# A change to a kernel

A Trainium2 kernel in raw Bass. Each change is traced through the code before it is run; then its result is given, and at the end why.

## The inputs

From the reference program:

~~~python
D_MODEL = 1024
BATCH = 1
SEQ = 512
DEPTH = 1
N_META = 16
EPS = 1e-6
ATT_HEADS = 8
ATT_HEAD_DIM = 64
ATT_WIDTH = ATT_HEADS * ATT_HEAD_DIM
Q_BLOCK = 128
HGRN_HEADS = 8
HGRN_K = 128
HGRN_V = 128
HGRN_KEY_WIDTH = HGRN_HEADS * HGRN_K
HGRN_WIDTH = HGRN_HEADS * HGRN_V
HGRN_CHUNK = 64
N_GROUPS = 4
EXPERTS_PER_GROUP = 8
N_EXPERTS = N_GROUPS * EXPERTS_PER_GROUP
TOP_K = 2
EXPERT_FF = 512
MOE_BLOCK = 128
IN_SIZES = (ATT_WIDTH, ATT_WIDTH, ATT_WIDTH, ATT_HEADS, HGRN_KEY_WIDTH, HGRN_KEY_WIDTH, HGRN_WIDTH, HGRN_WIDTH, D_MODEL, D_MODEL)
IN_WIDTH = sum(IN_SIZES)
D_FF = 2816
FOURIER_GROUPS = 8
FOURIER_GROUP_DIM = 64
D_FOURIER = FOURIER_GROUPS * FOURIER_GROUP_DIM
D_SCONV = 512
SCONV_WIDTH = 3
DN_HEADS = 4
DN_HEAD_DIM = 128
D_DN = DN_HEADS * DN_HEAD_DIM
DN_CONV_WIDTH = 3
CHUNK = 64
N_BRANCH = 3
PROJ_SIZES = (D_FOURIER, 3 * D_SCONV, 3 * D_DN, D_DN, 2 * DN_HEADS, 2 * DN_HEADS, N_BRANCH * D_MODEL)
_drawn_inputs = setup_inputs
def setup_inputs(seed=0):
    out = dict(first_inputs(seed))
    for name, value in second_inputs(seed + 1).items():
        if name != "x":
            out[name + "_2"] = value
    return out
def setup_inputs(seed=0):
    import zlib
    import numpy as np
    out = dict(_drawn_inputs(seed))
    spreads = {}
    factors = {'hgrn_norm_w': 3.416, 'b_router_group': 6.093, 'b_router_expert': 4.662, 'dn_norm_2': 3.91}
    for name, (base, spread) in spreads.items():
        noise = np.random.default_rng([zlib.crc32(name.encode()), seed]).standard_normal(out[name].shape)
        drawn = base * np.exp(spread * noise) if base else spread * noise
        out[name] = jnp.asarray(drawn.astype(out[name].dtype))
    for name, factor in factors.items():
        out[name] = (out[name] * factor).astype(out[name].dtype)
    return out
~~~

## The kernel

This version passes the check below. Parts that the changes do not touch are left out, as marked.

~~~python
from contextlib import ExitStack
import numpy as np
import concourse.bass as bass
from concourse import mybir
F32 = mybir.dt.float32
F32R = mybir.dt.float32r
I32 = mybir.dt.int32
U32 = mybir.dt.uint32
ALU = mybir.AluOpType
ACT = mybir.ActivationFunctionType
AX = mybir.AxisListType.X
MUL, ADD, SUB, MAX = ALU.mult, ALU.add, ALU.subtract, ALU.max
D, NM, S, L = 1024, 16, 512, 528
HF = 264
FF, NE, EFF = 2816, 32, 512
CAP = 64
NOV = 16
NBLK = NE + NOV
C2, NC2 = 88, 6
LF, FOLD = L // 2 + 1, ((0, 88), (88, 176), (176, 265))
EPS = 1e-6
SLOT = 2048
NSLOT = 4
BIG = 1e30
SETS = {"log": "natural_log_exp_and_others", "exp": "exp_and_others", "sigmoid": "sigmoid_and_others",
        "silu": "silu_and_others"}
HOLDS = {ACT.Ln: ("log",), ACT.Exp: ("log", "exp"), ACT.Tanh: ("exp", "sigmoid", "silu"), ACT.Sigmoid: ("sigmoid",),
         ACT.Silu: ("silu",)}
VECW = {"mix": 8, "lb": 16, "hn": 1, "ffn": 8, "fin": 8, "g": 48, "sc": 12, "dc": 36, "dn": 1, "fb": 1, "al": 8,
        "dt": 8, "rb": 36}
CONW = {"id": 128, "u": 128, "ui": 128, "li": 128, "tri": 128, "mf": 128, "mb": 128, "lv": 7 * 64, "rst": L, "io": 64,
        "tok": 4}
def offsets(widths):
    at, n = {}, 0
    for name, w in widths.items():
        at[name] = n
        n += w
    return at, n
VEC, NVEC = offsets(VECW)
CON, NCON = offsets(CONW)
def constants():
    c = np.zeros((128, NCON), np.float32)
    p = np.arange(128)[:, None]
    f = np.arange(128)[None, :]
    def put(k, a):
        c[:a.shape[0], CON[k]:CON[k] + a.shape[1]] = a
    put("id", (p == f) * 1.0)
    put("u", (p < f) * 1.0)
    put("ui", (p <= f) * 1.0)
    put("li", (p >= f) * 1.0)
    put("tri", np.where(f <= p, 0.0, -BIG))
    put("mf", np.where(p <= f, 0.0, -BIG))
    put("mb", np.where(p >= f, 0.0, -BIG))
    for n in range(7):
        h = 64 >> n
        j = np.arange(64)
        t = j // h * 2 * h + h + j % h
        put_at = CON["lv"] + 64 * n
        c[:, put_at:put_at + 64] = (p // (2 * h) == t[None] // (2 * h)) & (p % (2 * h) < h)
    r = np.ones((128, L), np.float32)
# ... lines 61 to 67 stand in the diff
        m = (p // (2 * b) == f // (2 * b)) & (p % (2 * b) < b) & (f % (2 * b) >= b)
        lv2[:, 0, n] = m
        lv2[:, 1, n] = m.T
    k = np.outer(np.arange(LF), np.arange(LF)) % L
    dft = np.stack([np.cos(2 * np.pi * k / L), -np.sin(2 * np.pi * k / L)]) / np.sqrt(L * 64.0)
    dft[0, LF - 1] /= 2
    full = np.zeros((len(FOLD), 128, 2, LF), np.float32)
    for n, (r0, r1) in enumerate(FOLD):
        full[n, :r1 - r0] = dft[:, r0:r1].transpose(1, 0, 2)
    k = np.outer(np.arange(64), np.arange(64)) % 64
    small = np.zeros((128, 256), np.float32)
    for g in range(2):
        small[64 * g:64 * g + 64, 64 * g:64 * g + 64] = np.cos(2 * np.pi * k / 64)
        small[64 * g:64 * g + 64, 128 + 64 * g:192 + 64 * g] = np.sin(2 * np.pi * k / 64)
    return {"con": c, "lv2": np.ascontiguousarray(lv2[:, :, :, :C2]).reshape(128, -1), "dft": full.reshape(len(FOLD), 128, 2 * LF), "dfs": small}
class Sig:
    def __init__(self, sem, base, engine):
        self.sem, self.base, self.n, self.engine = sem, base, 0, engine
    def next(self):
        self.n += 1
        return self.sem
    def landing(self):
        self.n += 16
        return self.sem
    def at(self, n):
        return self.sem, self.base + n
    def last(self):
        return self.sem, self.base + self.n
class Signals:
    def __init__(self, nc):
        self.nc, self.idle, self.open, self.count = nc, {}, [], 0
    def take(self, engine, name):
        idle = self.idle.setdefault(engine, [])
        if idle:
            sem, base = idle.pop(0)
        else:
            self.count += 1
            sem, base = self.nc.alloc_semaphore(f"{engine}_{name}{self.count}"), 0
        s = Sig(sem, base, engine)
        self.open.append(s)
        return s
    def pe(self, name):
        return self.take("pe", name)
    def dve(self, name):
        return self.take("dve", name)
    def act(self, name):
        return self.take("act", name)
    def pool(self, name):
        return self.take("pool", name)
    def dma(self, name):
        return self.take("dma", name)
    def pdma(self, name):
# ... lines 120 to 128 left out
        self.P, self.V, self.A, self.G, self.SP = nc.tensor, nc.vector, nc.scalar, nc.gpsimd, nc.sync
        self.sig = Signals(nc)
        self.ps = nc.alloc_psum_tensor("ps", [128, 8, 512], F32).ap()
# ... lines 132 to 153 left out
        at = -(-self.nc.sbuf_base // 32) * 32
        x = st.enter_context(self.nc.sbuf_tensor(name, shape, F32)).ap() if st else self.sb(name, shape)
        return x, self.nc.alloc_sbuf_tensor_at(name + "r", shape, F32R, offset=at).ap()
    def at(self, name, shape, offset, dt=F32):
        return self.nc.alloc_sbuf_tensor_at(name, shape, dt, offset=offset).ap()
# ... lines 159 to 179 left out
    def pair(self, n=3):
# ... lines 181 to 263 left out
        sig = k.sig
# ... lines 265 to 318 left out
        k.V.scalar_tensor_tensor(out=out[:, m, self.r0:L], in0=x[:, m, self.r0:L], scalar=w[m],
                                 in1=k.rb[:, 0:self.n], op0=MUL, op1=MUL).then_inc(self.scaled.next(), 1)
# ... lines 321 to 330 left out
        sig = k.sig
# ... lines 332 to 342 left out
        k.V.scalar_tensor_tensor(out=self.lo[:, m, c], in0=k.hT[:, m, c], scalar=self.gains[m],
                                 in1=self.hi[:, m, c].bitcast(F32), op0=MUL, op1=SUB).then_inc(self.parts.low.next(), 1)
# ... lines 345 to 375 left out
        self.k, self.place, self.size, self.before = k, [], [], {}
# ... lines 377 to 403 left out
        self.before[i] = j
# ... lines 405 to 418 left out
        V, h = self.k.V, h.bitcast(F32)
# ... lines 420 to 474 left out
        sig = k.sig
# ... lines 476 to 628 left out
        k, V = self.k, self.k.V
# ... lines 630 to 669 left out
        k, V, i = self.k, self.k.V, p % 2
# ... lines 671 to 676 left out
    def pool(self):
        k, G = self.k, self.k.G
        G.wait_ge(*self.gate_dve.at(5))
        for p in range(4):
            if p >= 2:
                G.wait_ge(*self.value.at(8 * (p - 1)))
            G.dma_start(self.ka[64:65, p % 2], self.fx[2 * p:2 * p + 2, 2, :]).then_inc(self.c_row[p % 2].landing(), 16)
# ... lines 684 to 687 left out
        sig = k.sig
# ... lines 689 to 730 left out
        k, V = self.k, self.k.V
# ... lines 732 to 738 left out
        V.scalar_tensor_tensor(out=k.hT[:, m, NM:L], in0=self.gt[:, m % 2, :], scalar=1.0,
                               in1=k.ps[:, self.bank["prod", m], :], op0=ADD, op1=MUL).then_inc(self.mixed.next(), 1)
# ... lines 741 to 754 left out
        self.k, self.oh, self.branch, self.ahead = k, oh, branch, ahead
# ... lines 756 to 764 left out
        sig = k.sig
# ... lines 766 to 780 left out
        self.np = self.nr = 0
# ... lines 782 to 798 left out
    def pool(self):
        G = self.k.G
        G.memset(self.Kl, 0.0).then_inc(self.zero.next(), 1)
        G.memset(self.sc, 0.0).then_inc(self.zero.next(), 1)
# ... lines 803 to 983 left out
        k, V = self.k, self.k.V
# ... lines 985 to 1014 left out
        k, V, W, i = self.k, self.k.V, self.W, h % 2
# ... lines 1016 to 1041 left out
        k, V, i = self.k, self.k.V, h % 2
# ... lines 1043 to 1093 left out
        k, V, i, i3 = self.k, self.k.V, h % 2, h % 3
# ... lines 1095 to 1116 left out
        self.k, self.oh, self.oh_at, self.gt, self.nrm, self.W = k, oh, oh_at, gt, nrm, W
# ... lines 1118 to 1120 left out
        sig = k.sig
# ... lines 1122 to 1182 left out
        k, V, W = self.k, self.k.V, self.W
# ... lines 1184 to 1209 left out
    def pool(self):
        k, G = self.k, self.k.G
        G.wait_ge(*self.po.low.at(8))
        G.dma_start(self.oh, k.spill1[:, :, NM:L]).then_inc(self.back.landing(), 16)
# ... lines 1214 to 1237 left out
        oh = st.enter_context(k.nc.sbuf_tensor("oh", [128, 8, S], F32)).ap()
# ... lines 1239 to 1241 left out
            rec = Hgrn(k, st2, oh, branch, W, part, W2)
            k.spill1 = k.nc.dram_tensor("hspill1", [128, 8, L], F32, kind="Internal").ap()
            k.spilled = k.sig.pdma("spilled")
            k.G.dma_start(k.spill1, k.hT).then_inc(k.spilled.landing(), 16)
            rec.pool()
            rec.sp()
            for w, n in (("w_oh", 8), ("w_o", 4)):
                for m in range(n):
                    for x in range(2):
                        W2.load(k.a[w][m, :, 1024 * x:1024 * x + 1024])
            rec.pe()
            rec.act()
            rec.dve()
            k.join(*rec.sigs, k.spilled)
            k.sig.close(loads + W2.sigs)
        norm = Norm(k, NM, True)
        mix = MixOut(k, st, oh, oh_at, branch.gt, norm, W2)
        mix.pe()
        mix.act()
        mix.dve()
        mix.pool()
        k.join(*mix.sigs)
        k.sig.close(loads + norm.sigs + [mix.gained, mix.logits, mix.lg_out])
    return mix, [s.last() for s in mix.sigs]
class Route:
    def __init__(self, k, st, mix, nxt):
        self.k, self.mix, self.norm, self.nxt = k, mix, mix.nrm, nxt
        sb = lambda name, shape, dt=F32: st.enter_context(k.nc.sbuf_tensor(name, shape, dt)).ap()
        self.lg, self.oh = sb("lg", [128, 4, 36]), sb("roh", [128, 2, 4, 32])
        self.ee, self.e2, self.pre = sb("ree", [128, 4, 32]), sb("re2", [128, 4, 32]), sb("rpre", [128, 4, 32])
        self.g4, self.s = sb("rg4", [128, 3, 16]), sb("rs", [128, 16, 8])
        self.nb, self.io = sb("rnb", [128, 3, 32]), sb("rio", [128, 64])
        self.gate = sb("gate", [128, 2, 4])
        self.R, self.B, self.G = sb("rR", [128, 8, 64]), sb("rB", [128, 8, NBLK]), sb("rG", [128, 8, NBLK])
        self.tokens, self.pair, self.gates = sb("rtok", [64, NBLK]), sb("rpair", [128, NE // 2]), sb("rgates", [128, NBLK])
        self.row, self.rt = sb("rrow", [128, S]), sb("rroot", [128, 4])
        self.idx, self.ov = sb("idx", [64, NBLK], U32), k.at("ov", [1, 1 + NOV], 229280, I32)
        self.ovf = sb("rovf", [1, NOV])
        self.lgT, self.ac = sb("lgT", [36, S]), sb("eact", [128, 2, 512])
        self.lgT2 = k.sq[0:36, 0, 0:S]
        self.cmp = self.lgT[0:1, 0:32 * NOV].rearrange("p (n e) -> p n e", n=NOV)
        self.xT, self.hT = sb("exT", [128, 2, 8, 64]), sb("ehT", [128, 2, 4, 64])
        sb("rpad", [128, (mix.oh_at - k.nc.sbuf_base) // 4])
        self.raw, self.xg = mix.oh, sb("xg", [128, 4, D])
        self.sent = k.uT.rearrange("p a c -> p (a c)")[:, 0:4 * D].rearrange("p (i d) -> p i d", i=4)
        sig = k.sig
        self.lturn, self.rturn, self.tturn = sig.pe("lturn"), sig.pe("rturn"), sig.pe("rootturn")
        self.rank, self.pick = sig.pe("rank"), sig.pe("pick")
        self.lg_out, self.rooted = mix.lg_out, sig.act("rooted")
        self.gexp, self.vexp, self.rowed = (sig.act(n) for n in ("gexp", "vexp", "row"))
        self.biased, self.gdiff, self.vdiff, self.both = (sig.dve(n) for n in ("biased", "gdiff", "vdiff", "both"))
        self.summed = sig.dve("rsummed")
        self.step, self.ranked, self.placed = sig.dve("step"), sig.dve("ranked"), sig.dve("placed")
# ... lines 1295 to 1300 stand in the diff
        self.row_pe(0)
        self.bank["lturn"] = b = k.pair()
        P.wait_ge(*self.norm.root.at(1))
        for i in range(4):
            ins = k.mm(k.ps[:, b + 1, i:i + 1], k.rb[0:1, 128 * i:128 * i + 128], k.ones[0:1, 0:1], True, True)
        ins.then_inc(self.tturn.next(), 1)
        P.wait_ge(*self.lg_out.at(2))
        for i in range(4):
            for h, lgT in enumerate((self.lgT, self.lgT2)):
                ins = k.mm(k.ps[:, b, 36 * i:36 * i + 36], lgT[:, 128 * i:128 * i + 128], k.ident[0:36, 0:36], h == 0, h == 1)
        ins.then_inc(self.lturn.next(), 1)
        k.give((b, b + 1), self.biased.at(1), self.rooted.at(1))
        for i in range(1, 4):
            self.row_pe(i)
        P.wait_ge(*self.both.at(1))
        self.bank["rank"] = b = k.pair()
        flat = lambda x: x.rearrange("p a e -> p (a e)")
        k.mm(k.ps[:, b, 0:128], k.con["u"], flat(self.e2), True, False)
        P.wait_ge(*self.summed.at(4))
        k.mm(k.ps[:, b, 32:128], k.ones, flat(self.pre[:, 0:3, :]), False, True)
        ins = k.mm(k.ps[:, b + 1, 0:32], k.ones, self.pre[:, 3, :], True, True)
        ins.then_inc(self.rank.next(), 1)
        k.give((b, b + 1), self.ranked.at(1))
        P.wait_ge(*self.placed.at(1))
        self.bank["pick"] = b = k.pair()
        for j in range(8):
            ins = k.mm(k.ps[0:64, b, 0:NBLK], self.R[:, j, :], self.B[:, j, :], j == 0, j == 7)
        ins.then_inc(self.pick.next(), 1)
        for h in range(2):
            for j in range(8):
                k.mm(k.ps[64 * h:64 * h + 64, b + 1, NBLK:NBLK + NE // 2], self.R[:, j, :], self.B[:, j, h:NE:2], j == 0, j == 7)
        P.wait_ge(*self.spread.at(1))
        for h in range(2):
            for j in range(8):
                ins = k.mm(k.ps[64 * h:64 * h + 64, b + 1, 0:NBLK], self.R[:, j, :], self.G[:, j, :], j == 0, j == 7)
        ins.then_inc(self.pick.next(), 1)
        k.give((b, b + 1), self.given.at(3))
    def row_pe(self, i):
        k = self.k
        self.bank["row", i] = b = k.pair()
        for x in range(8):
            ins = k.tr(k.ps[:, b + x // 4, 128 * (x % 4):128 * (x % 4) + 128],
                       self.raw[:, x, 128 * i:128 * i + 128])
        ins.then_inc(self.rturn.next(), 1)
        k.give((b, b + 1), self.rowed.at(2 * i + 2))
    def row_act(self, i):
        A, ps, b = self.k.A, self.k.ps, self.bank["row", i]
        A.wait_ge(*self.rturn.at(i + 1))
        for j in range(2):
            A.activation(self.sent[:, i, 512 * j:512 * j + 512], ps[:, b + j, :], ACT.Copy, scale=self.rt[:, i:i + 1]).then_inc(
                self.rowed.next(), 1)
    def act(self):
        k, A = self.k, self.k.A
        self.norm.root_act()
        A.wait_ge(*self.tturn.at(1))
        A.copy(self.rt, k.ps[:, self.bank["lturn"] + 1, 0:4]).then_inc(self.rooted.next(), 1)
        A.wait_ge(*self.rooted.at(1))
        self.row_act(0)
        gd = self.g4[:, 2, :]
        k.table(ACT.Exp)
        A.wait_ge(*self.gdiff.at(1))
        A.activation(gd, gd, ACT.Exp).then_inc(self.gexp.next(), 1)
        self.row_act(1)
        self.row_act(2)
        v2 = self.s[:, 5, 0:4]
        A.wait_ge(*self.vdiff.at(1))
        A.activation(v2, v2, ACT.Exp).then_inc(self.vexp.next(), 1)
        self.row_act(3)
    def pool(self):
        k, G = self.k, self.k.G
        G.dma_start(k.hT[:, :, 0:NM], k.a["m2T"]).then_inc(k.ld_m2.landing(), 16)
# ... lines 1372 to 1377 stand in the diff
        V.tensor_tensor(eq, eq, w, MUL).then_inc(s.next(), 1)
        V.wait_ge(*s.last())
        V.tensor_reduce(m, eq, AX, MAX).then_inc(s.next(), 1)
        V.wait_ge(*s.last())
        V.tensor_tensor(out, eq, m.unsqueeze(2).to_broadcast(list(eq.shape)), ALU.is_equal).then_inc(s.next(), 1)
    def dve(self):
        k, V, mix, iota = self.k, self.k.V, self.mix, self.k.con["io"]
        for j in range(8):
            V.tensor_scalar(self.row[:, 64 * j:64 * j + 64], iota, 64.0 * j, None, ADD)
        V.tensor_scalar(self.io, iota, -1.0, 64.0, MUL, ADD).then_inc(self.step.next(), 1)
        V.wait_ge(*self.norm.root.at(1))
        for h, lgT in enumerate((self.lgT, self.lgT2)):
            V.wait_ge(*mix.logits.at(7 + h))
            p = slice(64 * h, 64 * h + 36)
            V.tensor_tensor(lgT, k.ps[p, mix.lg_bank, :], k.rb[p, 0:S], MUL).then_inc(self.lg_out.next(), 1)
        self.choose_dve()
        self.place_dve()
    def choose_dve(self):
        k, V, s = self.k, self.k.V, self.step
        lg, oh, ee, e2, down, iota = self.lg, self.oh, self.ee, self.e2, self.io, k.con["io"]
        V.wait_ge(*self.lturn.at(1))
        V.tensor_tensor(lg, k.ps[:, self.bank["lturn"], 0:144].rearrange("p (a c) -> p a c", a=4),
                        k.vec["rb"].unsqueeze(1).to_broadcast([128, 4, 36]), ADD).then_inc(self.biased.next(), 1)
        gl = lg[:, :, 0:4]
        gm, gsum, pg = (self.s[:, j, 0:4] for j in range(3))
        v1, v2 = self.s[:, 4, 0:4], self.s[:, 5, 0:4]
        up = lambda x, n: x.unsqueeze(2).to_broadcast([128, 4, n])
        row = lambda x, n: x[:, 0:n].unsqueeze(1).to_broadcast([128, 4, n])
        g1, gx, gd = (self.g4[:, j, :].rearrange("p (a c) -> p a c", a=4) for j in range(3))
        V.wait_ge(*self.biased.at(1))
        V.tensor_reduce(gm, gl, AX, MAX).then_inc(s.next(), 1)
        V.wait_ge(*s.last())
        V.tensor_tensor(gd, gl, up(gm, 4), SUB).then_inc(self.gdiff.next(), 1)
        V.tensor_tensor(gx, gl, up(gm, 4), ALU.is_equal).then_inc(s.next(), 1)
        self.first_dve(g1, gx, row(down, 4))
        V.wait_ge(*self.gexp.at(1))
        V.tensor_reduce(gsum, gd, AX, ADD).then_inc(s.next(), 1)
        V.wait_ge(*s.last())
        V.reciprocal(pg, gsum).then_inc(s.next(), 1)
        V.tensor_scalar(gx, g1, -1.0, BIG, ADD, MUL).then_inc(s.next(), 1)
        V.wait_ge(*s.last())
        for i in range(4):
            V.tensor_tensor(ee[:, i, :].rearrange("p (g e) -> p g e", g=4),
                            lg[:, i, 4:36].rearrange("p (g e) -> p g e", g=4),
                            gx[:, i, :].unsqueeze(2).to_broadcast([128, 4, 8]), ADD).then_inc(s.next(), 1)
        V.wait_ge(*s.last())
        V.tensor_reduce(v1, ee, AX, MAX).then_inc(s.next(), 1)
        V.wait_ge(*s.last())
        V.tensor_tensor(e2, ee, up(v1, 32), ALU.is_equal).then_inc(s.next(), 1)
        self.first_dve(oh[:, 0], e2, row(down, 32))
        V.wait_ge(*s.last())
        V.scalar_tensor_tensor(out=ee, in0=oh[:, 0], scalar=-BIG, in1=ee, op0=MUL, op1=ADD).then_inc(s.next(), 1)
# ... lines 1430 to 1452 left out
        k, V, s = self.k, self.k.V, self.step
# ... lines 1454 to 1457 left out
        V.tensor_reduce(self.s[:, 7, :], prod, AX, ADD).then_inc(s.next(), 1)
    def place_dve(self):
        k, V, s = self.k, self.k.V, self.step
        oh, iota, b = self.oh, k.con["io"], self.bank["rank"]
        f = lambda j: self.s[:, j, :]
        nob, end = self.nb[:, 1, :], self.nb[:, 2, :]
        edge = self.row[:, 64:512:64]
        prod = k.sq[:, 0, 0:256].rearrange("p (k a e) -> p k a e", k=2, a=4)
        over = k.sq[:, 0, 256:480].rearrange("p (e n) -> p e n", n=7)
        past = k.sq[:, 1, 256:312].rearrange("p (j n) -> p j n", n=7)
        here = k.sq[:, 1, 0:384].rearrange("p (k a n) -> p k a n", k=2, a=4)
        four = lambda x: x.rearrange("p (k a) n -> p k a n", k=2)
        V.wait_ge(*self.rank.at(1))
        V.tensor_tensor(over, k.ps[:, b + 1, 0:32].unsqueeze(2).to_broadcast([128, 32, 7]),
                        edge.unsqueeze(1).to_broadcast([128, 32, 7]), ALU.is_gt).then_inc(s.next(), 1)
        V.tensor_tensor(prod, oh, k.ps[:, b, 0:128].rearrange("p (a e) -> p a e", a=4).unsqueeze(1).to_broadcast(
            [128, 2, 4, 32]), MUL).then_inc(self.ranked.next(), 1)
        V.wait_ge(*s.last())
        V.tensor_reduce(nob, over, AX, ADD).then_inc(s.next(), 1)
        V.wait_ge(*self.ranked.last())
        V.tensor_reduce(f(6), prod.rearrange("p k a e -> p (k a) e"), AX, ADD).then_inc(s.next(), 1)
        V.wait_ge(*s.last())
        V.tensor_tensor_scan(end, k.ones[:, 0:32], nob, 0.0, MUL, ADD).then_inc(s.next(), 1)
        V.tensor_tensor(past, f(6).unsqueeze(2).to_broadcast([128, 8, 7]),
                        edge.unsqueeze(1).to_broadcast([128, 8, 7]), ALU.is_ge).then_inc(s.next(), 1)
        V.wait_ge(*s.last())
        V.tensor_tensor(nob, end, nob, SUB).then_inc(s.next(), 1)
        V.tensor_reduce(f(9), past, AX, ADD).then_inc(s.next(), 1)
        V.wait_ge(*s.last())
        V.tensor_tensor(prod.rearrange("p k a e -> p (k a) e"), oh.rearrange("p k a e -> p (k a) e"),
                        nob.unsqueeze(1).to_broadcast([128, 8, 32]), MUL).then_inc(s.next(), 1)
        V.scalar_tensor_tensor(out=f(6), in0=f(9), scalar=-64.0, in1=f(6), op0=MUL, op1=ADD).then_inc(s.next(), 1)
        V.wait_ge(*s.last())
        V.tensor_reduce(f(8), prod.rearrange("p k a e -> p (k a) e"), AX, ADD).then_inc(s.next(), 1)
        V.tensor_tensor(self.R, iota.unsqueeze(1).to_broadcast([128, 8, 64]), f(6).unsqueeze(2).to_broadcast([128, 8, 64]),
                        ALU.is_equal)
        V.wait_ge(*s.last())
        V.tensor_tensor(f(11), f(9), f(8), ADD).then_inc(s.next(), 1)
        V.wait_ge(*s.last())
        V.scalar_tensor_tensor(out=f(11), in0=f(11), scalar=NE - 1.0, in1=f(7), op0=ADD, op1=SUB).then_inc(s.next(), 1)
        V.wait_ge(*s.last())
        V.scalar_tensor_tensor(out=f(10), in0=f(9), scalar=1.0, in1=f(11), op0=ALU.min, op1=MUL).then_inc(s.next(), 1)
        V.wait_ge(*s.last())
        V.tensor_tensor(f(10), f(10), f(7), ADD).then_inc(s.next(), 1)
        V.wait_ge(*s.last())
        V.tensor_tensor(here.rearrange("p k a n -> p (k a) n"), iota[:, 0:NBLK].unsqueeze(1).to_broadcast([128, 8, NBLK]),
                        f(10).unsqueeze(2).to_broadcast([128, 8, NBLK]), ALU.is_equal).then_inc(s.next(), 1)
        V.wait_ge(*s.last())
        V.tensor_tensor(four(self.B), here, k.con["tok"].unsqueeze(1).unsqueeze(3).to_broadcast([128, 2, 4, NBLK]),
                        MUL).then_inc(self.placed.next(), 1)
        V.wait_ge(*self.gated.at(2))
        V.tensor_tensor(four(self.G), here, self.gate.unsqueeze(3).to_broadcast([128, 2, 4, NBLK]), MUL).then_inc(
# ... lines 1510 to 1519 stand in the diff
                        iota[0:1, 0:NOV].unsqueeze(2).to_broadcast([1, NOV, 32]), ALU.is_le).then_inc(s.next(), 1)
        V.wait_ge(*s.last())
        V.tensor_reduce(self.ovf, self.cmp, AX, ADD).then_inc(s.next(), 1)
        V.wait_ge(*s.last())
        V.tensor_scalar(self.ov[:, 1:1 + NOV], self.ovf, NE - 1.0, None, ALU.min).then_inc(self.blocks.next(), 1)
        V.tensor_copy(self.ov[:, 0:1], end[0:1, 31:32]).then_inc(self.blocks.next(), 1)
class Experts:
    def __init__(self, k, st, route, more, free, nxt, ahead):
        self.nxt, self.ahead = nxt, ahead
        self.k, self.route, self.xg, self.idx = k, route, route.xg, route.idx
        sb = lambda name, shape, dt=F32: st.enter_context(k.nc.sbuf_tensor(name, shape, dt)).ap()
        self.more = more
        k.lend(*k.both("rmore", [128, more, SLOT], st), *free)
        self.xT, self.hT, self.ac = route.xT, route.hT, route.ac
        self.to = sb("eto", [128, 2, S], F32R)
        y, r = (x.rearrange("p a c -> p (a c)") for x in (k.uT, k.ul))
        part = lambda x, j: x[:, 1024 * j:1024 * j + 1024]
        self.yb, self.yl, self.yh = [part(y, j) for j in (0, 1)], [part(r, j) for j in (0, 1)], [part(r, j) for j in (2, 3)]
        self.chunk0 = k.loads
        sig = k.sig
        self.got = [sig.pdma(f"got{i}") for i in range(4)]
        self.xturn, self.hturn, self.into, self.outof = sig.pe("xturn"), sig.pe("hturn"), sig.pe("into"), sig.pe("outof")
        self.comb = sig.pe("ecomb")
        self.x_out, self.silu, self.y_act, self.high = sig.act("exout"), sig.act("silu"), sig.act("ey"), sig.act("eyhigh")
        self.prod, self.h_out, self.y_dve, self.low = sig.dve("eprod"), sig.dve("ehout"), sig.dve("ey"), sig.dve("eylow")
        self.ones, self.added = sig.dve("eones"), sig.dve("eadded")
        self.sigs = [self.added, self.outof, self.silu]
    def chunk_in(self, e):
        return self.chunk0 + (6 * e - 2 if e else 0)
    def chunk_out(self, e):
        return self.chunk0 + (6 * e + 8 if e < NE - 1 else 6 * e + 4)
    def bank(self, what, e):
        if what == "to" and e >= 4 * NE - 8:
            return 6 + e % 2
        return {"x": (0, 0), "in": (2, 3), "h": (4, 4), "out": (6, 7), "to": (1, 5)}[what][e % 2]
    def steps(self, e):
        return range(4 * (e - 3), 4 * (e - 3) + 4) if e >= 3 else ()
    def sp(self):
        k = self.k
        for e in range(NE + 1):
            if e < NE:
                for c in range(4):
                    k.load(k.a["w_ein"][e, c], 2048, self.into.at(4 * e + c + 1))
            if e:
                for c in range(2):
                    k.load(k.a["w_eout"][e - 1, c], 2048, self.outof.at(2 * (e - 1) + c + 1))
        k.take_back(self.more)
    def pe(self):
        self.rows_pe(0)
        for e in range(NE + 1):
            if e < NE:
                self.product_pe("in", e, self.xT[:, e % 2], self.chunk_in(e), 4, self.x_out.at(e + 1), self.into,
# ... lines 1572 to 1577 left out
            if e + 1 < NE:
# ... lines 1579 to 1595 left out
    def rows_pe(self, e):
# ... lines 1597 to 1599 left out
        for x in range(8):
            ins = k.tr(k.ps[:, b, 64 * x:64 * x + 64], self.xg[0:64, e % 4, 128 * x:128 * x + 128])
# ... lines 1602 to 1628 left out
    def act(self):
        k, A = self.k, self.k.A
        self.rows_act(0)
        for e in range(NE + 1):
            if e + 1 < NE:
# ... lines 1634 to 1636 left out
            if e < NE:
# ... lines 1638 to 1643 left out
            if e == NE:
# ... lines 1645 to 1649 left out
                if q >= 2:
                    A.wait_ge(*self.comb.at(8 * (q - 1)))
                A.copy(self.yb[q % 2][p:p + 64, 0:512], k.ps[0:64, self.bank("out", e - 1), :]).then_inc(
                    self.y_act.next(), 1)
                if p:
                    A.wait_ge(*self.y_dve.at(e))
                    A.wait_ge(*self.y_act.at(e))
                    A.copy(self.yh[q % 2], self.yb[q % 2]).then_inc(self.high.next(), 1)
    def rows_act(self, e):
        k, A = self.k, self.k.A
        A.wait_ge(*self.xturn.at(e + 1))
        if e >= 2:
            A.wait_ge(*self.into.at(4 * (e - 1)))
        A.copy(self.xT[:, e % 2].rearrange("p a c -> p (a c)"), k.ps[:, self.bank("x", e), :]).then_inc(
            self.x_out.next(), 1)
    def dve(self):
        k, V = self.k, self.k.V
        gates, pair = self.route.gates, self.route.pair
        for e in range(NE + 1):
            for n in self.steps(e)[0:3]:
                self.add_dve(n)
            if e:
                V.wait_ge(*self.hturn.at(e))
                if e >= 3:
                    V.wait_ge(*self.outof.at(2 * (e - 2)))
                V.tensor_copy(self.hT[:, (e - 1) % 2].rearrange("p a c -> p (a c)"),
                              k.ps[:, self.bank("h", e - 1), 0:256]).then_inc(self.h_out.next(), 1)
            if e < NE:
                h = self.ac[64:128, e % 2, :]
                V.wait_ge(*self.silu.at(e + 1))
                V.scalar_tensor_tensor(out=h, in0=h, scalar=gates[64:128, e:e + 1], in1=k.ps[64:128, self.bank("in", e), :],
                                       op0=MUL, op1=MUL).then_inc(self.prod.next(), 1)
            for n in self.steps(e)[3:]:
                self.add_dve(n)
            if e == NE:
                for i in range(3):
                    self.ahead.rest_dve(i)
            if e:
                q, p = (e - 1) // 2, 64 * ((e - 1) % 2)
                V.wait_ge(*self.outof.at(2 * e))
                V.tensor_copy(self.yb[q % 2][p:p + 64, 512:1024], k.ps[64:128, self.bank("out", e - 1), :]).then_inc(
                    self.y_dve.next(), 1)
                if p:
                    V.tensor_scalar(self.to[:, q % 2, :], self.route.row, pair[:, q:q + 1], None, ALU.is_equal).then_inc(
                        self.ones.next(), 1)
                    V.wait_ge(*self.high.at(q + 1))
                    V.tensor_tensor(self.yl[q % 2], self.yb[q % 2], self.yh[q % 2].bitcast(F32), SUB).then_inc(
                        self.low.next(), 1)
    def add_dve(self, n):
        k, h = self.k, self.k.hT[:, n % 8, NM:L]
        k.V.wait_ge(*self.comb.at(n + 1))
        if n >= 8:
# ... lines 1702 to 1707 stand in the diff
    def pool(self):
        k, G = self.k, self.k.G
        for e in range(4, NE):
            G.wait_ge(*self.xturn.at(e - 3))
            self.gather_pool(e)
    def gather_pool(self, e):
        k = self.k
        k.G.indirect_dma_start(out=self.xg[0:64, e % 4, :], out_offset=None, in_=k.vrow,
                               in_offset=bass.IndirectOffsetOnAxis(ap=self.idx[:, e:e + 1], axis=0),
                               bounds_check=S - 1, oob_is_err=False).then_inc(self.got[e % 4].landing(), 16)
class Overflow:
    def __init__(self, k, st, route):
        self.k, self.route, self.idx, self.ov = k, route, route.idx, route.ov
        sb = lambda name, shape, dt=F32: st.enter_context(k.nc.sbuf_tensor(name, shape, dt)).ap()
        self.wo, self.ix, self.xg = sb("ovw", [128, 4, SLOT]), sb("ovi", [64, 1], U32), sb("ovx", [64, D])
        self.xT, self.hb = sb("ovxT", [128, 8, 64]), sb("ovh", [64, 2, 512])
        self.hT, self.yb = sb("ovhT", [128, 4, 64]), sb("ovy", [64, D])
        self.tk, self.gt, self.to = sb("ovt", [64, 1]), sb("ovg", [64, 1]), sb("ovto", [64, S])
        sem = lambda n: Sig(k.nc.alloc_semaphore("over_" + n), 0, n)
        self.turned, self.into, self.outof = sem("turned"), sem("into"), sem("outof")
        self.picked, self.moved, self.gated, self.summed = sem("picked"), sem("moved"), sem("gated"), sem("summed")
        self.silu, self.got, self.spread = sem("silu"), sem("got"), sem("spread")
        self.there = [sem(f"weights{c}") for c in range(6)]
    def run(self, count, *before):
        k, nc = self.k, self.k.nc
        with nc.If(count > 0):
            k.join(*before)
            for s in before:
                k.SP.wait_ge(*s.last())
            with nc.Fori(0, NOV) as j:
                with nc.If(j < count):
                    e = k.SP.value_load(self.ov[0:1, bass.ds(j + 1, 1)], min_val=0, max_val=NE - 1)
                    self.sp(e)
                    self.dve(j)
                    self.pool()
                    self.pe()
                    self.act()
                    nc.all_engine_barrier()
                    n = self.got.sem.num
                    nc.gpsimd.dma_reset(range(n, n + 1))
                    nc.gpsimd.sem_clear(self.got.sem)
                    for s in (self.turned, self.into, self.outof, self.picked, self.moved, self.gated, self.summed,
                              self.silu, self.spread, *self.there):
                        nc.sync.sem_clear(s.sem)
                    nc.all_engine_barrier()
    def sp(self, e):
        k, SP = self.k, self.k.SP
        for c in range(4):
            SP.dma_start(self.wo[:, c, :], k.a["w_ein"][bass.ds(e, 1), c].rearrange("a p m -> (a p) m")).then_inc(
                self.there[c].landing(), 16)
        for c in range(2):
            SP.wait_ge(*self.into.at(c + 1))
            SP.dma_start(self.wo[:, c, :], k.a["w_eout"][bass.ds(e, 1), c].rearrange("a p m -> (a p) m")).then_inc(
# ... lines 1761 to 1767 stand in the diff
    def pe(self):
        k, P = self.k, self.k.P
        P.wait_ge(*self.got.at(16))
        for x in range(8):
            ins = k.tr(k.ps[:, 0, 64 * x:64 * x + 64], self.xg[:, 128 * x:128 * x + 128])
        ins.then_inc(self.turned.next(), 1)
        P.wait_ge(*self.moved.at(1))
        for c in range(4):
            P.wait_ge(*self.there[c].at(16))
            for t in (2 * c, 2 * c + 1):
                for h in range(2):
                    o = 1024 * (t % 2) + 512 * h
                    ins = k.mm(k.ps[0:64, 1 + h, :], self.xT[:, t, :], self.wo[:, c, o:o + 512], t == 0, t == 7)
            ins.then_inc(self.into.next(), 1)
        P.wait_ge(*self.gated.at(1))
        for x in range(4):
            ins = k.tr(k.ps[:, 3, 64 * x:64 * x + 64], self.hb[:, 1, 128 * x:128 * x + 128])
        ins.then_inc(self.turned.next(), 1)
        P.wait_ge(*self.moved.at(3))
        for c in range(2):
            P.wait_ge(*self.there[4 + c].at(16))
            for t in (2 * c, 2 * c + 1):
                for h in range(2):
                    o = 1024 * (t % 2) + 512 * h
                    ins = k.mm(k.ps[0:64, 4 + h, :], self.hT[:, t, :], self.wo[:, c, o:o + 512], t == 0, t == 3)
            ins.then_inc(self.outof.next(), 1)
        P.wait_ge(*self.summed.at(2))
        for m in range(8):
            ins = k.mm(k.ps[:, m, :], self.yb[:, 128 * m:128 * m + 128], self.to, True, True)
        ins.then_inc(self.spread.next(), 1)
    def act(self):
        k, A = self.k, self.k.A
        A.wait_ge(*self.into.at(4))
# ... lines 1801 to 1813 stand in the diff
        V.wait_ge(*self.turned.at(2))
        V.tensor_copy(self.hT.rearrange("p a c -> p (a c)"), k.ps[:, 3, 0:256]).then_inc(self.moved.next(), 1)
        V.wait_ge(*self.outof.at(2))
        for c in range(2):
            V.tensor_copy(self.yb[:, 512 * c:512 * c + 512], k.ps[0:64, 4 + c, :]).then_inc(self.summed.next(), 1)
        V.wait_ge(*self.spread.at(1))
        for m in range(8):
            h = k.hT[:, m, NM:L]
            ins = V.tensor_tensor(h, h, k.ps[:, m, :], ADD)
        ins.then_inc(self.summed.next(), 1)
class BlockEnd:
    def __init__(self, k):
        self.k, sig = k, k.sig
        self.lo = k.at("ful1", [128, 8, L], 116928, F32R)
        self.squares, self.acc = k.at("bsq", [128, 8, S], 204896), k.at("bacc", [128, S], 221280)
        self.um = k.at("bum", [128, 8, NM], 223328)
        k.ld_m2 = sig.pdma("m2")
        self.parts = Parts(k, "b")
        self.small, self.gathered, self.scale_h = sig.dve("fsmall"), sig.dve("fgathered"), sig.dve("fscaled")
        self.mhigh, self.mlow = sig.act("mhigh"), sig.dve("mlow")
        self.msum, self.mlog, self.mroot = sig.pe("msum"), sig.act("mlog"), sig.act("mroot")
        self.square, self.sumsq, self.log, self.root = sig.act("square"), sig.pe("sumsq"), sig.act("log"), sig.act("root")
        self.mean, self.rlog, self.rroot, self.rsum = sig.pe("fmean"), sig.act("rlog"), sig.act("rroot"), sig.dve("rsum")
        self.sigs = [self.small, self.gathered, self.scale_h, self.mhigh, self.mlow, self.msum, self.mlog, self.mroot,
                     self.square, self.sumsq, self.log, self.root, self.mean, self.rlog, self.rroot, self.rsum,
                     self.parts.high, self.parts.low, k.ld_m2]
    def constants_dve(self):
        k, V, g, fin = self.k, self.k.V, self.k.vec["fin"], self.k.fin
        V.memset(k.eps2, EPS * EPS).then_inc(self.small.next(), 1)
        V.tensor_tensor(fin[:, 0, :], g, g, MUL).then_inc(self.small.next(), 1)
        V.tensor_tensor(fin[:, 1, :], g, k.vec["g"][:, 0:8], MUL).then_inc(self.small.next(), 1)
        V.wait_ge(*self.small.at(2))
        V.tensor_scalar(fin[:, 0, :], fin[:, 0, :], EPS, None, ADD).then_inc(self.small.next(), 1)
    def meta_dve(self):
        k, V, x = self.k, self.k.V, self.k.hT[:, :, 0:NM]
        y = k.sq[:, 0, 0:8 * NM].rearrange("p (a c) -> p a c", a=8)
        V.wait_ge(*k.ld_m2.at(16))
        V.tensor_tensor(y, x, x, MUL).then_inc(self.small.next(), 1)
    def meta_pe(self):
        k = self.k
        k.take(7)
        k.P.wait_ge(*self.small.at(5))
        for m in range(8):
            ins = k.mm(k.ps[:, 7, 0:NM], k.ones, k.sq[:, 0, NM * m:NM * m + NM], m == 0, m == 7)
        ins.then_inc(self.msum.next(), 1)
        k.give((7,), self.mlog.at(1))
    def meta_act(self):
        k, A, rb = self.k, self.k.A, self.k.rb[:, 0:NM]
        k.table(ACT.Ln)
        A.wait_ge(*self.msum.at(1))
        A.activation(rb, k.ps[:, 7, 0:NM], ACT.Ln, bias=k.eps[:, 0:1], scale=1.0 / D).then_inc(self.mlog.next(), 1)
        A.wait_ge(*self.mlog.at(1))
        A.activation(rb, rb, ACT.Exp, scale=-0.5).then_inc(self.mroot.next(), 1)
    def act(self, added, W):
# ... lines 1868 to 1871 left out
        for m in range(8):
            A.wait_ge(*added.at(4 * NE - 7 + m))
# ... lines 1874 to 1884 left out
    def dve(self, exp, W):
        k, V, um = self.k, self.k.V, self.um
        V.tensor_tensor(um, k.hT[:, :, 0:NM], k.vec["g"][:, 0:8].unsqueeze(2).to_broadcast([128, 8, NM]), MUL).then_inc(
            self.small.next(), 1)
        add = lambda m: exp.add_dve(4 * NE - 8 + m)
# ... lines 1890 to 1911 left out
        k.V.scalar_tensor_tensor(out=self.lo[:, m, NM:L], in0=k.hT[:, m, NM:L], scalar=k.fin[:, 1, m:m + 1],
                                 in1=k.uh[:, m, NM:L].bitcast(F32), op0=MUL, op1=SUB).then_inc(self.parts.low.next(), 1)
    def pe(self, exp):
        self.exp = exp
        for m in range(6):
            exp.to_pe(4 * NE - 8 + m)
    def between_pe(self, t):
        if t == 0:
            self.k.P.wait_ge(*self.mlow.at(1))
        if t in (1, 2):
            self.exp.to_pe(4 * NE - 3 + t)
# ... lines 1923 to 1936 left out
        V, acc = self.k.V, self.squares[:, 0, :]
# ... lines 1938 to 1956 left out
        k.V.scalar_tensor_tensor(out=h, in0=h, scalar=k.vec["fin"][:, m:m + 1], in1=k.sq[:, 0, 0:S], op0=MUL,
                                 op1=MUL).then_inc(self.scale_h.next(), 1)
def experts(k, mix, free, kept):
    W = Split(k, "f1")
    end = BlockEnd(k)
    with ExitStack() as st:
        route = Route(k, st, mix, end)
        end.constants_dve()
        route.pe()
        route.act()
        route.dve()
        route.pool()
        with ExitStack() as st2:
            exp = Experts(k, st2, route, 10, free, end, W)
            k.join(*route.rows)
# ... lines 1972 to 1974 left out
            for eng in (k.P, k.V, k.A, k.G, k.SP):
                eng.wait_ge(*route.blocks.last())
            count = k.nc.values_load(route.ov[0:1, 0:1], min_val=0, max_val=NOV - 1)
# ... lines 1978 to 1981 left out
        with ExitStack() as st2:
            Overflow(k, st2, route).run(count, *exp.sigs, *exp.got)
# ... lines 1984 to 2129 left out
        k, r0, V, W, y, nxt = self.k, self.r0, self.k.V, self.W, self.k.uT, self.nxt
# ... lines 2131 to 2179 left out
        k, V, r0 = self.k, self.k.V, self.r0
        h = k.hT[:, m, r0:L]
        V.wait_ge(*self.post.scaled.at(m + 1))
        V.scalar_tensor_tensor(out=h, in0=k.uT[:, m, r0:L], scalar=0.5, in1=h, op0=MUL, op1=ADD).then_inc(
            self.added.next(), 1)
# ... lines 2185 to 2211 left out
    V.scalar_tensor_tensor(out=out, in0=xb[:, 1:L + 1], scalar=w[1], in1=out, op0=MUL, op1=ADD).then_inc(step.next(), 1)
    V.wait_ge(*step.last())
    V.scalar_tensor_tensor(out=out, in0=xb[:, 2:L + 2], scalar=w[2], in1=out, op0=MUL, op1=ADD).then_inc(step.next(), 1)
# ... lines 2215 to 2222 left out
        sig = k.sig
# ... lines 2224 to 2257 left out
        k, V = self.k, self.k.V
# ... lines 2259 to 2261 left out
        k, V = self.k, self.k.V
# ... lines 2263 to 2267 left out
        V.scalar_tensor_tensor(out=x, in0=x, scalar=0.0, in1=y, op0=MAX, op1=ADD).then_inc(self.x_max.next(), 1)
        V.wait_ge(*self.x_max.last())
        V.wait_ge(*self.eal.at(1))
        V.scalar_tensor_tensor(out=self.g, in0=x, scalar=-1.0,
                               in1=self.ea[0:C2].unsqueeze(1).to_broadcast([C2, NC2, 8]), op0=MUL,
                               op1=MUL).then_inc(self.g_out.next(), 1)
# ... lines 2274 to 2283 left out
        k, V = self.k, self.k.V
# ... lines 2285 to 2307 left out
        sig = k.sig
# ... lines 2309 to 2379 left out
    def pool(self):
        k, G = self.k, self.k.G
        G.dma_start(self.dfs, k.a["dfs"]).then_inc(self.there_s.landing(), 16)
        for n in range(3):
            G.dma_start(self.dft[:, n].rearrange("p a c -> p (a c)"), k.a["dft"][n]).then_inc(self.there[n].landing(), 16)
# ... lines 2385 to 2420 left out
        k, V = self.k, self.k.V
# ... lines 2422 to 2486 left out
        k, V, b = self.k, self.k.V, self.bank["small", j]
# ... lines 2488 to 2498 left out
        sig = k.sig
# ... lines 2500 to 2539 left out
        yield from self.out_pe("S", m, tiles(kt(w[:, 512:1024], 4), 4), self.sc, NM, pair, self.s_mul.at(m + 1))
# ... lines 2541 to 2565 left out
        k, V, W, gt = self.k, self.k.V, self.W, self.gt
# ... lines 2567 to 2578 left out
        V.scalar_tensor_tensor(out=mg, in0=gt[:, 0, :], scalar=1.0, in1=k.ps[:, self.bank["F", m], :], op0=ADD,
                               op1=MUL).then_inc(self.f_out.next(), 1)
# ... lines 2581 to 2583 left out
        V.scalar_tensor_tensor(out=gt[:, 1, :], in0=gt[:, 1, :], scalar=1.0, in1=k.ps[:, self.bank["S", m], :], op0=ADD,
                               op1=MUL).then_inc(self.s_mul.next(), 1)
# ... lines 2586 to 2593 left out
    def pool(self, m):
        k, G = self.k, self.k.G
        for _ in range(31):
            yield 1
        G.wait_ge(*self.sigm.at(3 * m + 3))
        G.dma_start(self.gd[:, m, :], self.gt[:, 0, :]).then_inc(self.sent.landing(), 16)
        yield 1
# ... lines 2601 to 2621 left out
        sig = k.sig
# ... lines 2623 to 2681 left out
    def at(self, x, d, n):
        return x[:, d, C2 * n:C2 * n + C2]
# ... lines 2684 to 3042 left out
        V = self.k.V
# ... lines 3044 to 3069 left out
        k, V = self.k, self.k.V
# ... lines 3071 to 3074 left out
        k, V = self.k, self.k.V
        V.wait_ge(*self.root.at(2 * h + x + 1))
        y = self.source(n, h)
        V.scalar_tensor_tensor(out=y, in0=y, scalar=128.0 ** -0.5 if n == "q" else 1.0, in1=k.rb, op0=MUL,
                               op1=MUL).then_inc(self.unit.next(), 1)
# ... lines 3080 to 3115 left out
        k, V = self.k, self.k.V
# ... lines 3117 to 3125 left out
        k, V, dec = self.k, self.k.V, self.dec
# ... lines 3127 to 3151 left out
        V = self.k.V
# ... lines 3153 to 3165 left out
        k, V = self.k, self.k.V
# ... lines 3167 to 3176 left out
        S = self.Sd[:, d, :]
# ... lines 3178 to 3191 left out
        k, V, rb = self.k, self.k.V, self.k.rb[:, 0:S]
        fill(1)
        V.wait_ge(*self.oroot.at(h + 1))
        V.scalar_tensor_tensor(out=rb, in0=rb, scalar=k.vec["dn"], in1=self.z, op0=MUL, op1=MUL).then_inc(
            self.ogate.next(), 1)
        V.wait_ge(*self.ogate.last())
        V.tensor_tensor(self.dn[:, h, :], self.of[:, NM:L], rb, MUL).then_inc(self.dn_out.next(), 1)
    def pool(self):
        for h in range(4):
            for d in range(2):
                self.decay_pool(h, d)
            for m in (2 * h, 2 * h + 1):
                for _ in self.gates.pool(m):
                    pass
    def decay_pool(self, h, d):
        G, dec, i = self.k.G, self.dec, 2 * h + d
# ... lines 3208 to 3224 left out
        sig = k.sig
# ... lines 3226 to 3243 left out
        G = self.k.G
        after(G, net.kk.at(8), net.qd_out.at(8), net.unit.at(8), self.gates.sent.last())
        G.dma_start(self.gb[:, :, NM:L], self.gates.gd).then_inc(self.g_back.landing(), 16)
    def pool(self):
        k, G = self.k, self.k.G
        G.wait_ge(*self.pm.low.at(8))
        G.dma_start(k.hT, k.spill2).then_inc(self.h_back.landing(), 16)
# ... lines 3251 to 3299 left out
        k, V, W, y = self.k, self.k.V, self.W, self.gb
# ... lines 3301 to 3338 left out
        k, V = self.k, self.k.V
# ... lines 3340 to 3388 left out
def layout(i):
# ... lines 3390 to 3396 left out
    def put(n, a):
        vec[:a.shape[0], VEC[n]:VEC[n] + a.shape[1]] = a
    put("mix", col(i["norm_mix_w"][0]))
    put("lb", np.concatenate([col(i["hgrn_lb_logits"][0]), col(i["hgrn_lb_logits"][1])], 1))
    put("hn", col(i["hgrn_norm_w"][0]))
    put("ffn", col(i["norm_ffn_w"][0]))
    put("fin", col(i["norm_final_w"]))
    put("g", np.concatenate([col(i["norm_gains_2"][0, j]) for j in range(6)], 1))
    put("sc", np.concatenate([col(i["sconv_w_2"][0, j]) for j in range(3)], 1))
    put("dc", np.concatenate([col(i["dn_conv_w_2"][0, j]) for j in range(3)], 1))
    put("dn", col(i["dn_norm_2"][0]))
    put("fb", i["attn_forget_b"][0][:, None])
    put("al", np.broadcast_to(i["dn_A_log_2"][0].reshape(1, 8), (128, 8)))
    put("dt", np.broadcast_to(i["dn_dt_bias_2"][0].reshape(1, 8), (128, 8)))
    put("rb", np.broadcast_to(np.concatenate([i["b_router_group"][0], i["b_router_expert"][0]])[None], (128, 36)))
# ... lines 3412 to 3414 left out
    at = lambda j, t: w[:, :, s[j] + 128 * t:s[j] + 128 * t + 128]
# ... lines 3416 to 3426 left out
    o["w_ein"] = e.reshape(NE, 4, 2, 128, 1024).transpose(0, 1, 3, 2, 4).reshape(NE, 4, 128, 2048)
    e = i["w_expert_out"][0]
    o["w_eout"] = e.reshape(NE, 2, 2, 128, 1024).transpose(0, 1, 3, 2, 4).reshape(NE, 2, 128, 2048)
# ... lines 3430 to 3442 left out
    at = lambda j, m: w[:, :, s2[j] + 128 * m:s2[j] + 128 * m + 128]
# ... lines 3444 to 3484 left out
~~~

## The check

Each version is built for the chip and then run in the instruction-level simulator with its race detector on. The run must end, and the outputs must be finite and agree with the reference within bounds. A version can fail by a data race, a semaphore race, a deadlock, NaN or inf, wrong values, a read of memory that it has not written, or a refusal by the build. The simulator fills memory that was never written with NaN and refuses most reads of bytes that still belong to an earlier tile. The race detector takes semaphore waits and drains, with what follows from them, as order. Queue order serves between TensorE's matmuls and transposes, except in the row-tile case below; on another engine it does not order a compute instruction's write after an earlier compute instruction's read, whatever the distance. It also counts as data races, when nothing orders them, two engines on one PSUM bank and 32-partition quadrant, reads included; two matmuls from different row tiles of one tiling mode into one bank and quadrant; and two Pool instructions in which different Q7 cores both read or both write the same 16 partitions, the cores being counted from each operand's start partition. A wait on an engine's compute instruction covers its earlier compute instructions. Most reads of SBUF or PSUM bytes last written under another tensor's name are refused, padding included.

## Change 1, to the kernel above

~~~diff
--- before.py
+++ after.py
@@ -61,7 +61,7 @@
     r[:, [0, 16, 144, 272, 400]] = 0.0
     put("rst", r)
     put("io", np.broadcast_to(np.arange(64.0), (128, 64)))
-    put("tok", np.arange(128.0)[:, None] + 128 * np.arange(4)[None])
+    put("tok", S - np.arange(128.0)[:, None] - 128 * np.arange(4)[None])
     lv2 = np.zeros((128, 2, 7, 128), np.float32)
     for n in range(7):
         b = 1 << n
@@ -1295,6 +1295,7 @@
         self.gated, self.indexed, self.blocks = (sig.dve(n) for n in ("gated", "indexed", "blocks"))
         self.spread, self.given = sig.dve("spread"), sig.dve("given")
         self.rows = [sig.pdma(f"rows{i}") for i in range(4)]
+        self.cleared = sig.pool("cleared")
         self.bank = {}
     def pe(self):
         k, P = self.k, self.k.P
@@ -1372,6 +1373,8 @@
         for i in range(4):
             G.wait_ge(*self.rowed.at(2 * i + 2))
             G.dma_start(k.vrow[128 * i:128 * i + 128, :], self.sent[:, i, :]).then_inc(self.rows[i].landing(), 16)
+        G.wait_ge(*self.rturn.at(4))
+        G.memset(self.xg[0:64], 0.0).then_inc(self.cleared.next(), 1)
     def first_dve(self, out, eq, w):
         V, s, m = self.k.V, self.step, self.s[:, 3, 0:4]
         V.wait_ge(*s.last())
@@ -1510,10 +1513,11 @@
             self.spread.next(), 1)
         b = self.bank["pick"]
         V.wait_ge(*self.pick.at(1))
-        V.tensor_copy(self.idx, k.ps[0:64, b, 0:NBLK]).then_inc(self.indexed.next(), 1)
-        V.tensor_copy(self.tokens, k.ps[0:64, b, 0:NBLK]).then_inc(self.given.next(), 1)
+        V.tensor_scalar(self.idx, k.ps[0:64, b, 0:NBLK], -1.0, float(S), MUL, ADD).then_inc(self.indexed.next(), 1)
+        V.tensor_scalar(self.tokens, k.ps[0:64, b, 0:NBLK], -1.0, float(S), MUL, ADD).then_inc(self.given.next(), 1)
         V.wait_ge(*self.pick.at(2))
-        V.tensor_copy(self.pair, k.ps[:, b + 1, NBLK:NBLK + NE // 2]).then_inc(self.given.next(), 1)
+        V.tensor_scalar(self.pair, k.ps[:, b + 1, NBLK:NBLK + NE // 2], -1.0, float(S), MUL, ADD).then_inc(
+            self.given.next(), 1)
         V.tensor_copy(self.gates, k.ps[:, b + 1, 0:NBLK]).then_inc(self.given.next(), 1)
         self.nxt.meta_dve()
         V.tensor_tensor(self.cmp, end[0:1].unsqueeze(1).to_broadcast([1, NOV, 32]),
@@ -1702,6 +1706,7 @@
             k.V.wait_ge(*self.added.at(n - 7))
         k.V.tensor_tensor(h, h, k.ps[:, self.bank("to", n), :], ADD).then_inc(self.added.next(), 1)
     def first_pool(self):
+        self.k.G.wait_ge(*self.route.cleared.at(1))
         self.k.G.wait_ge(*self.route.indexed.at(1))
         for e in range(4):
             self.gather_pool(e)
@@ -1761,7 +1766,7 @@
                 self.there[4 + c].landing(), 16)
     def pool(self):
         k, G = self.k, self.k.G
-        G.wait_ge(*self.picked.at(1))
+        G.wait_ge(*self.picked.at(2))
         G.indirect_dma_start(out=self.xg, out_offset=None, in_=k.vrow,
                              in_offset=bass.IndirectOffsetOnAxis(ap=self.ix, axis=0), bounds_check=S - 1,
                              oob_is_err=False).then_inc(self.got.landing(), 16)
@@ -1801,13 +1806,14 @@
         A.activation(self.hb[:, 0, :], k.ps[0:64, 1, :], ACT.Silu).then_inc(self.silu.next(), 1)
     def dve(self, j):
         k, V = self.k, self.k.V
+        V.memset(self.xg, 0.0).then_inc(self.picked.next(), 1)
         V.tensor_copy(self.ix, self.idx[:, bass.ds(j + NE, 1)]).then_inc(self.picked.next(), 1)
         V.tensor_copy(self.tk, self.route.tokens[:, bass.ds(j + NE, 1)]).then_inc(self.picked.next(), 1)
         V.tensor_copy(self.gt, self.route.gates[0:64, bass.ds(j + NE, 1)]).then_inc(self.picked.next(), 1)
         V.wait_ge(*self.turned.at(1))
         V.tensor_copy(self.xT.rearrange("p a c -> p (a c)"), k.ps[:, 0, :]).then_inc(self.moved.next(), 1)
         V.wait_ge(*self.silu.at(1))
-        V.wait_ge(*self.picked.at(3))
+        V.wait_ge(*self.picked.at(4))
         V.scalar_tensor_tensor(out=self.hb[:, 1, :], in0=self.hb[:, 0, :], scalar=self.gt, in1=k.ps[0:64, 2, :], op0=MUL,
                                op1=MUL).then_inc(self.gated.next(), 1)
         V.tensor_scalar(self.to, self.route.row[0:64], self.tk, None, ALU.is_equal).then_inc(self.moved.next(), 1)
~~~

### Trace

1. Hunks in order.
   - `put("tok", S - ...)`: the constant [128, 4] holds 512 − token.
   - `self.cleared = sig.pool("cleared")`: one more Pool signal.
   - `Route.pool`: wait `rturn.at(4)`, then `G.memset(self.xg[0:64], 0.0)` incrementing `cleared`.
   - `place_dve`: `idx`, `tokens` and `pair` become `tensor_scalar(x, -1.0, 512.0, MUL, ADD)` out of PSUM banks b and b+1; the increments on `indexed` and `given` stay.
   - `first_pool`: wait `cleared.at(1)`.
   - `Overflow.pool`: `picked.at(1)` becomes `picked.at(2)`.
   - `Overflow.dve`: `V.memset(self.xg, 0.0)` first, incrementing `picked`; the later wait is `picked.at(4)`.

2. The constant. p [128, 1] and a [1, 4] broadcast to [128, 4]. Token 0 gives 512, token 300 (p=44, a=2) gives 512−44−256 = 212, token 511 gives 512−127−384 = 1. No token maps to 0, so 0 means an empty cell. `S` is the module's 512. The only printed reader is `four(self.B)`; a reader in left-out lines cannot be checked.

3. Are the picked values exact? `ps[0:64, b, 0:NBLK]` sums R·B over j = 0..7; R and `here` are 0/1. A filled cell has one nonzero product, 1..512, an integer exact in fp32. Then −v + 512 gives 512−512 = 0, 512−212 = 300, 512−1 = 511. An empty cell gives 512. The U32 output is never negative.

4. Legality of the new `tensor_scalar`: VectorE may read fp32 PSUM, there is one tensor input, two immediates, and the outputs `idx` U32 [64, 48], `tokens` [64, 48], `pair` [128, 16] are the old ones in SBUF. Shapes match.

5. Counts there. `indexed` gets 1; `given` gets tokens 1, pair 2, gates 3. `k.give((b, b + 1), self.given.at(3))` still fits. The reads of bank b follow `pick.at(1)`, those of bank b+1 follow `pick.at(2)`. No engine or bank order changed.

6. What does index 512 do? The gather has `bounds_check=S - 1, oob_is_err=False`, so rows with 512 > 511 are left unwritten rather than read from `vrow`. The Trainium skill does not say how a skipped row counts toward completion. The flag plainly asks for skipping without an error, and `landing()` expects 16 from the whole DMA, since SWDGE posts from all 16 engines whatever the shape ("DMA: Bandwidth & Descriptors"). A small uncertainty stays.

7. Do skipped rows leave unwritten memory for `rows_pe`, which transposes all of `self.xg[0:64, e % 4, ...]`? For e = 0..3 the memset covers partitions 0..63 of all four slots under the name `xg`. For e = 4, slot 0 holds zeros or expert 0's rows; for e = 31, slot 3 holds rows left by experts 27, 23 and so on. All are finite. Partitions 64..127 are not read by it.

8. Do stale rows alter the result? `gates` is built from `G`, which is 0 in an empty cell, and `scalar=gates[64:128, e:e + 1]` multiplies the hidden row by 0; silu of finite data stays finite. Besides, `self.to` compares `route.row` (0..511) with `pair` = 512, so no column matches. The padding now selects no token at all, where it formerly selected token 0 with gate 0. Values agree.

9. Race of the memset with the old bytes. `rpad` places `xg` at `mix.oh_at`, so 4·1024·4 = 16384 bytes overlay `oh`, 8·512·4 = 16384. The readers of `raw` are `row_pe(0..3)`, each with one `rturn` increment, 4 in all. `G.wait_ge(*self.rturn.at(4))` therefore follows the last transpose. Earlier TensorE reads, the logits among them, are covered by that completion. Vector or Scalar accesses to `oh` belong to Hgrn or MixOut; `k.join(*mix.sigs)` and the waits ahead of the transposes cover what is printed, though MixOut's inner lines are left out. Moreover G has already waited for `rowed.at(8)`, whose last ACT copy follows `root_act` on that queue.

10. Memset against neighbours on Pool. Ahead of it are DMAs from `sent` (in `uT`) to `vrow`, other bytes. After it, the gathers write `xg` by DMA. Queue order would not finish the memset; `G.wait_ge(*self.route.cleared.at(1))` does, since completion means all eight cores drained ("GPSIMD Engine Reference"). For e ≥ 4, `gather_pool` comes later on the same queue, after `xturn`. The gathers' own loop waits are unchanged.

11. Could this deadlock? PE reaches `rturn` 4 before its wait on `both.at(1)`. `row_pe(i)` takes banks that ACT or Vector frees; nothing there needs `cleared`. G already waited for `rowed` 8, which implies four `rturn`. Only Pool waits on `cleared`.

12. Semaphore reuse: `take` returns an idle Pool semaphore with its base or allocates one. The increment and the wait are both on G, and the wait precedes any later Pool increment, so a later owner's increment cannot meet it. The total semaphore number cannot be formed from the printed lines; this adds at most one.

13. Overflow order. `picked` counts are memset 1, `ix` 2, `tk` 3, `gt` 4. The Pool wait at 2 covers both the zeroed `xg` and `ix`. The DVE wait at 4 covers `gt` and `tk` before their scalar use. Left unshifted, the old 1 would have admitted the gather before `ix`, and the old 3 the scalar use of `gt` before its copy; both were shifted, and no other printed wait uses `picked`.

14. Overflow across trips. For j = 1, PE's read of `xg` in trip 0 lies before `nc.all_engine_barrier()`, and `sem_clear(s.sem)` for `picked` lies between two barriers. So the memset of trip 1 is ordered and its increment starts from 0. A last trip at j = 15 would use column 47 of 48. On the first trip the memset writes bytes once owned by Experts' buffers; `k.join(*before)` with `exp.sigs` and `exp.got` precedes it, and the neighbouring `ix` write sits in the same place.

15. Overflow reads: `xg` [64, 1024] is wholly written by the memset, rows with index 512 stay zero, `tk` = 512 gives a zero row of `to`, and `gt` = 0. `ovx` did not grow, so SBUF space is unchanged.

16. Weighing. No certain fault was met. The riskiest new access is the Pool memset over the former `oh` bytes, closed by `G.wait_ge(*self.rturn.at(4))` and, toward the gathers, by `cleared.at(1)`. What remains is the handling of skipped rows and the left-out MixOut and closing lines. The forecast is that the version should pass.

Verdict before the run: it passes the check (chance of passing: 88 in 100).

### Result

The version passed the check. It also gave the right result on a Trainium2 chip.

## Why change 1 passed

A near version failed with a data race:

~~~text
RaceCondition: Single-core race (core 0)
WRITE(xg) without proper synchronization with prior op READ(oh) which is PE instruction #3245, but this WRITE is only synchronized with PE instructions through #3244.
Prior Instruction I-6292 :  PE Matmult wait:S[act_v23]>=13 out=[dt.float32@ps_set:[[4096, 36], [1, 512]]] in=[dt.float32@oh_set:[[4096, 128], [1, 512]], dt.float32@wr_set:[[288, 128], [1, 36]]] start_tensor_calc=True stop_tensor_calc=False tile_size=(128, 64) tile_position=(0, 0)  update:S[pe_sumsq11]++1
Current Instruction I-6887 :  PL Memset out=[dt.float32@xg_set:[[4096, 64], [1, 4096]]] mode=Const constant=0  update:S[pool_hzero49]++1
~~~

From that version to this one:

~~~diff
--- before.py
+++ after.py
@@ -1371,8 +1371,9 @@
         k, G = self.k, self.k.G
         G.dma_start(k.hT[:, :, 0:NM], k.a["m2T"]).then_inc(k.ld_m2.landing(), 16)
-        G.memset(self.xg[0:64], 0.0).then_inc(self.cleared.next(), 1)
         for i in range(4):
             G.wait_ge(*self.rowed.at(2 * i + 2))
             G.dma_start(k.vrow[128 * i:128 * i + 128, :], self.sent[:, i, :]).then_inc(self.rows[i].landing(), 16)
+        G.wait_ge(*self.rturn.at(4))
+        G.memset(self.xg[0:64], 0.0).then_inc(self.cleared.next(), 1)
     def first_dve(self, out, eq, w):
         V, s, m = self.k.V, self.step, self.s[:, 3, 0:4]
~~~

`rpad` puts `xg` at `mix.oh_at`, so the new Pool memset writes bytes that TensorE reads as `oh`. Its half, partitions 0 to 63 with 4·1024·4 = 16384 bytes each, covers all of `oh` there (8·512·4 = 16384).

What keeps it right is the memset's new place, behind the loop's last wait `rowed.at(8)`, whose ACT copies follow `rturn.at(4)`, and behind `G.wait_ge(*self.rturn.at(4))`, which states the same order directly. The checker's stated rule is that a wait on an engine's compute instruction covers its earlier compute instructions. The fourth `rturn` increment sits on the last transpose of `row_pe(3)`, after every printed TensorE read of `oh`.

The near version placed the memset ahead of the loop, right behind the `m2T` DMA. Its message names the pair: WRITE(xg) by the Pool Memset I-6887 against READ(oh) by PE I-6292, a matmul of `wr` with 36 output rows, hence the router logits. The memset was ordered only through PE #3244, and the read is #3245. Even without that pair, nothing printed there held it behind the transposes of `self.raw`, which is `mix.oh`.

The move behind the loop's waits already removes both, and the added wait makes the order explicit. Toward the gathers, `G.wait_ge(*self.route.cleared.at(1))` orders the memset before the first DMA into `xg`.

The trace in hindsight. The forecast was right. Step 9 decided it: it found the overlay of `xg` on `oh`, recounted 16384 bytes on both sides, named the logits reads and closed them with `rturn.at(4)`. The message confirms that this was the live risk. 

Step 6 rested on a guess, that index 512 is skipped and the DMA still completes with its full 16; the simulator and chip runs settle it for these inputs. Step 9 left MixOut's inner accesses open and step 12 the semaphore total, and the build and race detector close both. Step 2's doubt about another reader of `tok` is settled by the correct values.

To carry over. When a change adds a write to a buffer laid over another tensor's bytes, list every reader and writer of the old name, DMAs and (off TensorE) the writing engine's own instructions included, and check that the waits or drains before the write cover all of them, not merely the most recent join.
